# A change to a kernel

A Trainium2 kernel in raw Bass. Each change is traced through the code before it is run; then its result is given, and at the end why.

## The inputs

From the reference program:

~~~python
D_MODEL = 1024
BATCH = 1
SEQ = 512
DEPTH = 1
CHUNK = 64
Q_BLOCK = 128
MIX_WIDTH = D_MODEL
CONV_CH = MIX_WIDTH // 2
CONV_K = 31
N_HEADS = 8
V_HEAD_DIM = (MIX_WIDTH - CONV_CH) // N_HEADS
QK_NOPE_DIM = 64
QK_ROPE_DIM = 32
QK_HEAD_DIM = QK_NOPE_DIM + QK_ROPE_DIM
Q_LORA_RANK = D_MODEL // 4
KV_LORA_RANK = D_MODEL // 8
ROPE_THETA = 10000.0
IN_WIDTH = 2 * CONV_CH + Q_LORA_RANK + KV_LORA_RANK + QK_ROPE_DIM
N_GROUPS = 4
EXPERTS_PER_GROUP = 8
N_EXPERTS = N_GROUPS * EXPERTS_PER_GROUP
TOP_K = 2
D_EXPERT = D_MODEL // 4
EPS = 1e-6
DEPTH_2 = 2
HEAD_DIM = 64
SWA_Q_HEADS = 8
SWA_KV_HEADS = 2
SWA_G = SWA_Q_HEADS // SWA_KV_HEADS
DSA_Q_HEADS = 8
DSA_KV_HEADS = 1
DSA_G = DSA_Q_HEADS // DSA_KV_HEADS
IDX_HEADS = 8
IDX_DIM = 32
TOPK_MAX = 256
WINDOW = 128
BLOCK = 128
PLE_DIM = 256
MIX_WIDTH_2 = (SWA_Q_HEADS + DSA_Q_HEADS) * HEAD_DIM
D_FF = -(-(8 * D_MODEL) // (3 * 256)) * 256
DN_ALPHA = (2 * DEPTH_2) ** 0.25
DN_BETA = (8 * DEPTH_2) ** -0.25
NEG = -1e30
def setup_inputs(seed=0):
    out = dict(first_inputs(seed))
    for name, value in second_inputs(seed + 1).items():
        if name != "x":
            out[name + "_2"] = value
    return out
def setup_inputs(seed=0):
    import zlib
    import numpy as np
    out = dict(_drawn_inputs(seed))
    spreads = {}
    factors = {'b_ada': 4.89,
     'norm_mix': 8.0,
     'conv_b': 8.0,
     'conv_ln_g': 8.0,
     'conv_ln_b': 8.0,
     'q_a_norm': 8.0,
     'kv_a_norm': 8.0,
     'q_norm': 8.0,
     'k_norm': 8.0,
     'norm_ffn': 7.461,
     'b_group': 64.0,
     'b_expert': 8.0,
     'attn_sinks_2': 8.0,
     'idx_k_g_2': 64.0,
     'idx_k_b_2': 64.0}
    for name, (base, spread) in spreads.items():
        noise = np.random.default_rng([zlib.crc32(name.encode()), seed]).standard_normal(out[name].shape)
        drawn = base * np.exp(spread * noise) if base else spread * noise
        out[name] = __import__('jax').numpy.asarray(drawn.astype(out[name].dtype))
    for name, factor in factors.items():
        out[name] = (out[name] * factor).astype(out[name].dtype)
    return out
~~~

## The kernel

This version passes the check below. Parts that the changes do not touch are left out, as marked.

~~~python
from contextlib import ExitStack
import numpy as np
import concourse.bass as bass
from concourse import mybir
P = 128
F32, F32R, BF16, I32 = mybir.dt.float32, mybir.dt.float32r, mybir.dt.bfloat16, mybir.dt.int32
ALU = mybir.AluOpType
ACT = mybir.ActivationFunctionType
AX = mybir.AxisListType.X
S, D = 512, 1024
T, C8 = S // P, D // P
CONV, TAPS = 512, 31
# ... lines 13 to 21 left out
NE = NG * EPG
FE = D // 4
EPS, LN_EPS = 1e-6, 1e-5
NEG = -1e30
HD = 64
FF = 2816
FC = FF // P
PLE = 256
KTOP = 128
LAYERS = 2
# ... lines 32 to 38 stand in the diff
CREDIT = 4
M_CREDIT = 8
THETA = 10000.0
TWO_PI = [6.28125, 0.0019350051879882812, 3.0199159819567e-07]
DN_SLOTS = 6
ROUND = 12582912.0
QA, KA, VA, QB, KB, VB, QI, KI, WI = 0, 512, 640, 768, 1280, 1344, 1408, 1664, 1696
IN_CUTS = [(QI, IN2), (QA, KA), (KA, QB), (QB, KB), (KB, QI)]
TURNED = [("qi", 0), ("qi", 1), ("ki", 0), ("qa", 0), ("qa", 1), ("qa", 2), ("qa", 3), ("ka", 0), ("ka", 1),
          ("kb", 0), ("qb", 0), ("qb", 1), ("qb", 2), ("qb", 3)]
WINDOWED = [*range(1, T), 0]
# ... lines 50 to 57 left out
class Banks:
    def __init__(self, before=None):
        self.before = before or [0] * 8
# ... lines 61 to 63 left out
    def take(self, key, bank=None, among=8):
        if bank is None:
            bank = self.next % among
            self.next = bank + 1
        self.where[key] = (bank, self.uses[bank])
        self.uses[bank] += 1
class Chain:
    def __init__(self, eng, sem):
        self.eng, self.sem, self.n = eng, sem, 0
# ... lines 73 to 83 left out
def plan_first():
# ... lines 85 to 99 left out
        for half in range(2):
# ... lines 101 to 113 left out
    for t in range(T):
        b.take(("o", t), bank=6 + t % 2)
# ... lines 116 to 124 left out
        for half in range(2):
# ... lines 126 to 136 left out
def plan_layer(before):
    b = Banks(before)
    for t in range(T):
        for half in range(2):
# ... lines 141 to 159 left out
    for n, (kind, t, h) in enumerate(UNITS):
        if h == 0:
            b.take(("o", kind, t), bank=6 + (n // 8) % 2)
        b.take(("s", kind, t, h), bank=n % 4)
        if n < T - 2:
            b.take(("in", n + 2, 4), bank=7)
        b.take(("pT", kind, t, h), bank=4 + n % 2)
        if n in TURN_AT:
            b.take(TURNED[TURN_AT[n]], bank=7)
# ... lines 169 to 172 left out
        for half in range(2):
# ... lines 174 to 180 left out
        for half in range(2):
            b.take(("pp", t, half))
    for half in range(2):
        b.take(("x1T", T - 1, half))
    for t in range(T):
        for half in range(2):
            b.take(("pg", t, half))
    for t in range(T):
        for half in range(2):
            b.take(("dn", t, half), bank=2 * t + half)
    return b
def split_product(pe, ps, x, w, start, stop):
    xh, xl = x
    wh, wl = w
    pe.matmul(ps, xh, wh, start=start, stop=False)
    pe.matmul(ps, xh, wl, start=False, stop=False)
    return pe.matmul(ps, xl, wh, start=False, stop=stop)
def build(nc, i, out, stop=None):
    ctx = ExitStack()
    with ctx:
        arena = ctx.enter_context(nc.sbuf_tensor("arena", [P, ARENA], F32))
        origin = nc.sbuf_base - 4 * ARENA
        def part(name, off, *shape, dt=F32R):
            ap = nc.alloc_sbuf_tensor_at(name, [P, int(np.prod(shape))], dt, offset=origin + 4 * off)[:]
            if len(shape) == 2:
                return ap.rearrange("p (a b) -> p a b", a=shape[0])
            if len(shape) == 3:
                return ap.rearrange("p (a b c) -> p a b c", a=shape[0], b=shape[1])
            return ap
        def at(off, *shape, dt=F32):
            n = int(np.prod(shape))
            ap = arena[:, off:off + n]
            if dt == BF16:
                ap = arena[:, off:off + n // 2].bitcast(BF16)
            elif dt == I32:
                ap = ap.bitcast(I32)
            if len(shape) == 2:
                return ap.rearrange("p (a b) -> p a b", a=shape[0])
            if len(shape) == 3:
                return ap.rearrange("p (a b c) -> p a b c", a=shape[0], b=shape[1])
            if len(shape) == 4:
                return ap.rearrange("p (a b c d) -> p a b c d", a=shape[0], b=shape[1], c=shape[2])
            return ap
        cursor = [0]
        def new(*shape, dt=F32):
            o = cursor[0]
            n = int(np.prod(shape))
            cursor[0] += (n + 1) // 2 if dt == BF16 else n
            cursor[0] += cursor[0] % 2
            return at(o, *shape, dt=dt)
        def sem(name):
            return ctx.enter_context(nc.semaphore(name))
        bank = [ctx.enter_context(nc.psum_tensor(f"bank{n}", [P, 512], F32)) for n in range(8)]
# ... lines 234 to 250 left out
        first_small = cursor[0]
# ... lines 252 to 276 left out
        end_small, cursor[0] = cursor[0], first_small
# ... lines 278 to 291 left out
        assert cursor[0] <= end_small
        cursor[0] = end_small
        gate_a = new(D)
        gate_f = new(D)
        cursor[0] += -cursor[0] % 8
        X = new(T, D)
        H = new(T, D)
        HT = new(C8, S)
        base = cursor[0]
        rt0 = base
        ada_w = [at(base, C8, 512), at(base + 4096, C8, 512)]
        w_out = at(base, C8, D)
        off = base + 8192
# ... lines 305 to 338 left out
        xtmp = at(off + 1024, 2, 512)
        off += 2048
        assert off <= ARENA, off
        H0 = cursor[0] - C8 * S - T * D
        Q = at(H0, T, NH, QK)
# ... lines 344 to 361 stand in the diff
            ap = at(off, *shape, dt=dt)
            off += int(np.prod(shape))
            assert off <= ARENA, off
            return ap
        L = route(T, NG + NE)
        ramp = route(NE)
        slot0 = route(NE)
        ids_i = route(T, 2, dt=I32)
        ids = route(T, 2)
        gred = route(T, 4)
        geq = route(T, NG)
        gexp = route(T, NG)
        gsel = route(T, NG)
        ML = route(T, NE)
        tmp32 = route(T, NE)
        OH = [route(T, NE) for _ in range(2)]
        MM = route(T, NE)
        wts = route(T, 2)
        ered = route(T, 8)
        rank = route(T, NE)
        cnt = route(NE)
        pre = [route(NE) for _ in range(2)]
        off_e = route(NE)
        win_f = route(T, NE)
        win = route(T * NE + 2, dt=I32)
        rounds_f = route(4)
        rounds = route(2, dt=I32)
        dest_f = route(2, T, 2)
        dest = route(2, T, 2, dt=I32)
# ... lines 391 to 396 stand in the diff
        o = offB
        for a, b in IN_CUTS[1:]:
            w_in2.append(at(o, C8, b - a))
            o += C8 * (b - a)
        assert FC * S <= C8 * rest
# ... lines 402 to 409 left out
        pg_hi = part("w_pg_hi", offB, C8, D)
# ... lines 411 to 415 left out
        gu_lo = [part("gate_up_lo0", offB + C8 * rest, 2, C8, P), part("gate_up_lo1", H0, 2, C8, P)]
        HT_hi = part("ht_hi", H0 + T * D, C8, S)
        a_hi = [part(f"product_hi{n}", H0 + 2 * D + n * S, S) for n in range(2)]
        a_lo = [part(f"product_lo{n}", H0 + 3 * D + n * S, S) for n in range(2)]
        o = offB + C8 * IN2
        w_o2 = at(o, C8, D)
        gu_hi = [part(f"gate_up_hi{n}", o + 4 * D + n * 2 * D, 2, C8, P) for n in range(2)]
        dn_hi1, dn_lo1 = part("down_hi1", o + 4 * D, D), part("down_lo1", o + 5 * D, D)
        lnin_g = at(o, D)
        lnin_b = at(o + D, D)
        gu = [part(f"gate_up_whole{n}", o + n * 2 * D, 2, C8, P, dt=F32) for n in range(2)]
        o += C8 * D
        PJ = at(o, T, IN2)
        HT_lo = part("ht_lo", o, C8, S)
        SF = at(o + C8 * S, 2, S)
        o += T * IN2
        w_pg = part("w_pg_whole", o, C8, D, dt=F32)
        pg_lo = part("w_pg_lo", o, C8, D)
        w_dn = part("down_whole", o, DN_SLOTS, D, dt=F32)
        dn_hi = [part("down_hi0", o + DN_SLOTS * D, D), dn_hi1]
        dn_lo = [part("down_lo0", o + (DN_SLOTS + 1) * D, D), dn_lo1]
# ... lines 437 to 443 left out
        rt = H.rearrange("p t n -> p (t n)").rearrange("p (k n) -> p k n", k=4)
        O2 = at(H0, 2, T, 512)
        PLB = H
        lnG, lnB = gate_a, gate_f
        KD = gate_a.rearrange("p (t g n d) -> p t g n d", t=T, g=2, n=2)
# ... lines 449 to 452 left out
        class Use:
            def __init__(self, banks):
                self.b = banks
            def begin(self, pe, key, i=0):
# ... lines 457 to 459 left out
                return bank[n]
            def full(self, ins, key):
                ins.then_inc(bank_full[self.b.where[key][0]], 1)
            def read(self, eng, key, i=0):
                n, u = self.b.where[key]
                eng.wait_ge(bank_full[n], self.b.before[n] + u + 1 + i * self.b.uses[n])
                return bank[n]
# ... lines 467 to 471 left out
            def all_evacuated(self, eng, keys, i=0):
                last = {self.b.where[key][0]: key for key in sorted(keys, key=lambda k: self.b.where[k][1])}
                for key in last.values():
# ... lines 475 to 528 left out
        s_ediff = sem("expert_difference")
        s_masks = sem("expert_masks")
        s_dest = sem("destinations")
        s_fill = sem("slot_table_filled")
        s_slots = sem("slot_table_scattered")
        s_slotin = sem("slot_table_loaded")
# ... lines 535 to 543 stand in the diff
        m_atc = sem("product_copied")
        m_y = sem("down_done")
        m_ya = sem("down_copied_a")
        m_yb = sem("down_copied_b")
        m_st = [sem(f"rows_stored{n}") for n in range(4)]
        SCATTERED = 32
# ... lines 550 to 601 left out
        def apart(eng):
            eng.sem_inc(s_apart, 1)
# ... lines 604 to 616 left out
        def _(sp):
# ... lines 618 to 630 left out
            sp.dma_start(w_kv, i["w_kv_b"][0]).then_inc(s_wq, 16)
            for j in range(4, 12):
                load_ada(j)
            for n in (10, 11):
                u1.evacuated(sp, ("ada", n))
            sp.dma_start(w_out[:, 0:4], i["w_out"][0, 0:512].rearrange("(m p) n -> p m n", p=P)).then_inc(s_wout, 16)
# ... lines 637 to 651 stand in the diff
            for n in range(4):
                sp.wait_ge(m_st[n], SCATTERED)
            for g in range(2):
                for q in range(T):
# ... lines 656 to 674 stand in the diff
                sp.dma_start(Yin[:, t], expert_rows[2 * t * P:2 * (t + 1) * P].rearrange("(p k) n -> p k n", k=2)).then_inc(s_yin[t], 16)
            sp.wait_ge(b_free, 1)
            sp.dma_start(lnin_g, i["ln_in_g_2"].partition_broadcast(P)).then_inc(s_lnin, 16)
            sp.dma_start(lnin_b, i["ln_in_b_2"].partition_broadcast(P)).then_inc(s_lnin, 16)
            with sp.Fori(0, LAYERS) as l:
                def of(name):
                    return i[name][bass.ds(l, 1)]
# ... lines 682 to 708 left out
                with sp.Fori(0, FC // 2) as it:
                    for s in range(2):
                        sp.wait_ge(f_lo, l * FC + it * 2 + s - 2 + 1 + CREDIT)
                        for k in range(2):
                            sp.dma_start(gu[s][:, k], of("w_gu_2").rearrange("a (p c) (k f n) -> k f (a p) c n", c=C8, k=2, n=P)
                                         [k, bass.ds(it * 2 + s, 1)].rearrange("f p c n -> (f p) c n")).then_inc(d_gu[s], 16)
# ... lines 715 to 729 left out
        small = [
# ... lines 731 to 745 left out
            (gate_a, i["b_ada"][0, 2 * D:3 * D].partition_broadcast(P)),
# ... lines 747 to 751 left out
        def _(pool):
# ... lines 753 to 765 left out
            own.mark(pool.affine_select(ident, ident, [[-1, P]], ALU.not_equal, 1.0, base=0, channel_multiplier=1))
            own.mark(pool.affine_select(before_me, before_me, [[1, P]], ALU.is_gt, 0.0, base=0, channel_multiplier=-1))
            own.mark(pool.memset(chunk_mask[0:CHUNK, CHUNK:P], NEG))
            own.mark(pool.affine_select(own_mask, own_mask, [[-1, P]], ALU.is_ge, NEG, base=0, channel_multiplier=1))
            own.mark(pool.affine_select(prev_mask, prev_mask, [[1, P]], ALU.is_gt, NEG, base=0, channel_multiplier=-1))
# ... lines 771 to 782 left out
            own.mark(pool.iota(ramp, [[-1, NE]], base=NE, channel_multiplier=0, allow_small_or_imprecise_dtypes=True))
            own.mark(pool.iota(slot0, [[S, NE]], base=0, channel_multiplier=0, allow_small_or_imprecise_dtypes=True))
            own.mark(pool.iota(ids, [[2 * P, T], [1, 2]], base=0, channel_multiplier=2, allow_small_or_imprecise_dtypes=True))
            own.mark(pool.memset(slots_f, 1e6))
            own.settle()
            pool.memset(XsT[:, :, 2 * S:], 0.0).then_inc(s_pad, 1)
# ... lines 789 to 794 left out
            for t in range(T):
                for k in range(2):
                    pool.indirect_dma_start(slot_table, bass.IndirectOffsetOnAxis(dest[:, 1, t, k:k + 1], 0),
                                            ids[:, t, k:k + 1], None).then_inc(s_slots, 16)
            for t in range(T):
                for k in range(2):
                    pool.indirect_dma_start(sorted_rows, bass.IndirectOffsetOnAxis(dest[:, 0, t, k:k + 1], 0),
                                            H[:, t], None).then_inc(m_st[t], 16)
            u1.evacuated(pool, ("slots",))
            last_row = pool.to_reg(2 * S - 1)
            n_rounds = pool.value_load(rounds[0:1, 0:1], min_val=1, max_val=ROUNDS)
            with pool.Fori(0, n_rounds) as r:
                with pool.Fori(0, NE // 4) as it:
                    own.restart()
                    for s in range(4):
                        n = r * NE + it * 4 + s
                        pool.wait_ge(m_st[s], SCATTERED + 16 * (r * (NE // 4) + it))
                        own.link(pool.tensor_copy(idx_now[:, s:s + 1], slots_i[:, bass.ds((it * 4 + s) * ROUNDS + r, 1)]))
                        pool.wait_ge(m_ya, n + 1 + M_CREDIT)
                        pool.wait_ge(m_yb, n + 1 + M_CREDIT)
                        apart(pool)
                        pool.indirect_dma_start(expert_rows, bass.IndirectOffsetOnAxis(idx_now[:, s:s + 1], 0), Y[:, s], None,
# ... lines 817 to 825 left out
            with pool.Fori(0, LAYERS) as l:
# ... lines 827 to 836 left out
        def _(act):
# ... lines 838 to 847 left out
            for j in range(4):
                ps = u1.read(act, ("ada", j))
                u1.free(act.copy(mod_row0[:, j * 512:(j + 1) * 512], ps[:]), ("ada", j))
# ... lines 851 to 860 left out
            for t in range(T):
                ps = u1.read(act, ("lat", t))
                u1.free(act.copy(LATB[:, t], ps[:, 0:LAT]), ("lat", t))
# ... lines 864 to 869 left out
            for t in range(T):
                for half in range(2):
                    hs = slice(4 * half, 4 * half + 4)
                    ps = u1.read(act, ("q", t, half))
                    u1.free(act.copy(Q[:, t, hs], ps[:, 0:384].rearrange("p (h d) -> p h d", d=QK)), ("q", t, half))
                    ps = u1.read(act, ("kv", t, half))
                    kv = ps[:].rearrange("p (h d) -> p h d", d=NOPE + VD)
                    own.mark(act.copy(K[:, t, hs, 0:NOPE], kv[:, :, 0:NOPE]))
                    u1.free(act.copy(V[:, t, 256 * half:256 * half + 256].rearrange("p (h d) -> p h d", d=VD),
                                     kv[:, :, NOPE:]), ("kv", t, half))
            for j in range(4, 10):
                ps = u1.read(act, ("ada", j))
                dst = gate_part[:, j - 4] if j < 6 else mod_row1[:, (j - 6) * 512:(j - 5) * 512]
                u1.free(act.copy(dst, ps[:]), ("ada", j))
            act.wait_ge(s_hss, 1)
            act.activation(hr, hss, ACT.Sqrt).then_inc(s_hstd, 1)
            for j in (10, 11):
                ps = u1.read(act, ("ada", j))
                u1.read(act, ("gate_row", j - 6))
                u1.free(act.copy(gate_part[:, j - 10], ps[:]), ("ada", j))
            for h in range(NH):
                ps = u1.read(act, ("qT", h))
                u1.free(act.copy(QT[0:QK, h], ps[0:QK, :]), ("qT", h))
# ... lines 893 to 904 left out
            for j in range(4):
                ps = u1.read(act, ("oT", j))
                u1.free(act.copy(mixT[:, 4 + j], ps[:]), ("oT", j))
# ... lines 908 to 917 left out
            for t in range(T):
                act.wait_ge(s_x1, t + 1)
                act.activation(H[:, t], X[:, t], ACT.Square, accum_out=ss[:, t:t + 1]).then_inc(s_ss2, 1)
            for c in range(0, C8, 2):
                ps = u1.read(act, ("h2T", c))
                u1.free(act.activation(HT[:, c], ps[:], ACT.Identity, bias=mod[:, 2, c:c + 1],
                                       scale=mod[:, 3, c:c + 1]), ("h2T", c))
            act.wait_ge(s_gdiff, 1)
# ... lines 926 to 941 stand in the diff
                act.wait_ge(m_at, n + 1 + M_CREDIT)
                act.wait_ge(m_y, n - 2 + 1 + M_CREDIT)
                act.copy(AT[:, s % 2], bank[2 + s % 2][:, 0:2 * P].rearrange("p (c m) -> p c m", c=2)).then_inc(m_atc, 1)
            def copy_y(n, it, s):
                act.wait_ge(m_y, n + 1 + M_CREDIT)
                act.wait_ge(m_st[s], SCATTERED + 16 * it)
                act.copy(Y[:, s, 512:], bank[5 + 2 * (s % 2)][:]).then_inc(m_yb, 1)
# ... lines 949 to 965 stand in the diff
                act.activation(Yin[:, t, 1], Yin[:, t, 1], ACT.Copy, scale=wts[:, t, 1:2]).then_inc(s_w1, 1)
            act.sem_inc(f_s, CREDIT)
            act.sem_inc(f_hi, CREDIT)
            with act.Fori(0, LAYERS) as l:
                own.restart()
                def take_in(t, j):
                    a, b = IN_CUTS[j]
                    ps = u2.read(act, ("in", t, j), l)
                    u2.free(act.copy(PJ[:, t, a:b], ps[:, 0:b - a]), ("in", t, j))
                def take_turned(key, dst):
                    ps = u2.read(act, key, l)
                    u2.free(act.copy(dst, ps[:]), key)
                def take_tile(kind, t):
                    for half in range(2):
                        ps = u2.read(act, (kind, t, half), l)
                        u2.free(act.copy(HT[:, 4 * half:4 * half + 4, t * P:(t + 1) * P], ps[:].rearrange("p (c m) -> p c m", c=4)),
                                (kind, t, half))
                def split_x1(t):
                    for half in range(2):
                        ps = u2.read(act, ("x1T", t, half), l)
                        y_xhi.inc(act.copy(HT_hi[:, 4 * half:4 * half + 4, t * P:(t + 1) * P], ps[:].rearrange("p (c m) -> p c m", c=4)))
                def gate_up_high(it, s):
                    n = l * FC + it * 2 + s
                    act.wait_ge(d_gu[s], 32 * (l * (FC // 2) + it + 1))
                    act.wait_ge(f_g, n - 2 + 1 + CREDIT)
                    act.copy(gu_hi[s], gu[s]).then_inc(f_hi, 1)
                def ff_silu(it, s):
# ... lines 993 to 995 left out
                    act.activation(SF[:, s], bank[2 * s][:], ACT.Silu).then_inc(f_s, 1)
                def down_high(f):
# ... lines 998 to 1000 left out
                    act.copy(dn_hi[f % 2], w_dn[:, f % DN_SLOTS])
                    act.wait_ge(f_a, l * FC + f + 1 + CREDIT)
                    y_dhi.inc(act.copy(a_hi[f % 2], aT[:, f]))
# ... lines 1004 to 1027 left out
                def take_pt(n):
                    kind, t, h = UNITS[n]
                    w = width(n)
                    if n >= 3:
                        weighted2(act, n - 3, l)
                    ps = u2.read(act, ("pT", kind, t, h), l)
                    u2.free(act.copy(PT2[:, n % 3, 0:w], ps[:, 0:w]), ("pT", kind, t, h))
# ... lines 1035 to 1040 stand in the diff
                    ps = u2.read(act, ("s", kind, t, h), l)
                    u2.free(act.activation(Pr2[:, n % 4, 0:w], ps[:, 0:w], ACT.Exp, bias=nmx2[:, kk, t, h:h + 1],
# ... lines 1043 to 1050 stand in the diff
                    if kind == "a" and h == 7:
                        y_sinkd.wait(act, l, WINDOWED.index(t) + 1)
                        y_sinke.inc(act.activation(es2[:, t], es2[:, t], ACT.Exp))
                for n in range(len(UNITS) - 3, len(UNITS)):
                    take_pt(n)
                for j in range(C8):
# ... lines 1057 to 1060 left out
                for c in range(C8):
                    y_ghi.inc(act.copy(pg_hi[:, c], w_pg[:, c]))
# ... lines 1063 to 1070 left out
                gate_up_high(0, 0)
# ... lines 1072 to 1081 left out
                with act.Fori(0, FC // 2 - 1) as it:
                    gate_up_high(it, 1)
                    ff_silu(it, 0)
                    gate_up_high(it + 1, 0)
                    ff_silu(it, 1)
                gate_up_high(FC // 2 - 1, 1)
# ... lines 1088 to 1095 left out
        def _(dve):
# ... lines 1097 to 1104 left out
            def angles(cos, sin, blk, f0, n):
# ... lines 1106 to 1110 left out
                for part in TWO_PI:
                    own.link(dve.scalar_tensor_tensor(sin, cos, -part, sin, ALU.mult, ALU.add))
# ... lines 1113 to 1124 left out
            for t in range(T):
                dve.tensor_scalar(H[:, t], X[:, t], rstd[:, t:t + 1], None, ALU.mult).then_inc(s_xhat, 1)
# ... lines 1127 to 1175 left out
            for j in (4, 5):
                ps = u1.read(dve, ("gate_row", j))
                g = gate_a[:, (j % 2) * 512:(j % 2 + 1) * 512]
# ... lines 1179 to 1181 left out
            for n, (B, g) in enumerate(((Q, qn_g), (K, kn_g))):
# ... lines 1183 to 1195 left out
                own.mark(dve.tensor_tensor(x1, r[0], r[1], ALU.subtract))
# ... lines 1197 to 1217 left out
            def take_pt(n):
                t, h = divmod(n, NH)
                if n >= 3:
                    weighted(dve, n - 3)
                ps = u1.read(dve, ("pT", t, h))
                u1.free(dve.tensor_copy(PT[:, n % 3, 0:(t + 1) * P], ps[:, 0:(t + 1) * P]), ("pT", t, h))
# ... lines 1224 to 1229 left out
            for n in range(T * NH + 3):
# ... lines 1231 to 1235 left out
                if 2 <= n < T * NH + 2:
                    take_pt(n - 2)
# ... lines 1238 to 1249 left out
            for t in range(T):
                if t:
                    dve.wait_ge(s_x1, t)
                for half in range(2):
                    cs = slice(512 * half, 512 * half + 512)
                    ps = u1.read(dve, ("mix", t, half))
                    u1.free(dve.tensor_tensor(xtmp[:, half], ps[:], gate_a[:, cs], ALU.mult), ("mix", t, half))
                for half in range(2):
                    cs = slice(512 * half, 512 * half + 512)
# ... lines 1259 to 1266 left out
            for t in range(T):
                dve.tensor_scalar(H[:, t], X[:, t], rstd[:, t:t + 1], None, ALU.mult).then_inc(s_xhat2, 1)
# ... lines 1269 to 1289 left out
            dve.tensor_tensor(gexp, GL, wide(ered[:, :, 0], NG), ALU.subtract).then_inc(s_gdiff, 1)
# ... lines 1291 to 1300 left out
            dve.tensor_tensor(ered[:, :, 4], ered[:, :, 2], ered[:, :, 1], ALU.subtract).then_inc(s_ediff, 1)
# ... lines 1302 to 1322 left out
            own.link(dve.tensor_tensor(off_e, pre[k], cnt, ALU.subtract))
# ... lines 1324 to 1330 left out
                own.mark(dve.tensor_scalar(win_f[:, r], off_e, float(r * P), float(2 * S), ALU.add, ALU.min))
                own.mark(dve.tensor_scalar(tmp32[:, r], cnt, float(r * P), None, ALU.is_gt))
            own.settle()
            own.mark(dve.tensor_copy(win[:, 0:T * NE], win_f.rearrange("p t e -> p (t e)")))
            own.mark(dve.memset(win[:, T * NE:], 0))
# ... lines 1336 to 1341 stand in the diff
                for c in range(1, C8, 2):
                    ps = u1.read(dve, ("xsT", g, c))
                    u1.free(dve.tensor_scalar(XsT[:, c, g * S:(g + 1) * S], ps[:], mod[:, 3, c:c + 1], mod[:, 2, c:c + 1],
                                              ALU.mult, ALU.add), ("xsT", g, c))
# ... lines 1346 to 1361 stand in the diff
                dve.tensor_copy(Y[:, s, 0:512], bank[4 + 2 * (s % 2)][:]).then_inc(m_ya, 1)
            n_rounds = dve.value_load(rounds[0:1, 0:1], min_val=1, max_val=ROUNDS)
# ... lines 1364 to 1377 stand in the diff
                for half in range(2):
                    own.mark(dve.bn_stats(bst[:, t, half], X[:, t, 512 * half:512 * half + 512]))
                own.settle()
                return dve.bn_aggr(bag[:, t], bst[:, t])
            def normalise(t, gain, shift, rstd_ready):
                own.link(dve.scalar_tensor_tensor(X[:, t], X[:, t], bag[:, t, 0:1], gain, ALU.subtract, ALU.mult))
                rstd_ready()
                return dve.scalar_tensor_tensor(X[:, t], X[:, t], lrs[:, t:t + 1], shift, ALU.mult, ALU.add)
            for t in range(T):
                dve.wait_ge(s_yin[t], 16)
                dve.wait_ge(s_w1, t + 1)
                own.link(dve.scalar_tensor_tensor(Yin[:, t, 0], Yin[:, t, 0], wts[:, t, 0:1], Yin[:, t, 1], ALU.mult, ALU.add))
                own.link(dve.tensor_tensor(Yin[:, t, 0], Yin[:, t, 0], gate_f, ALU.mult))
                own.link(dve.tensor_tensor(X[:, t], X[:, t], Yin[:, t, 0], ALU.add))
# ... lines 1392 to 1395 left out
            dve.sem_inc(f_a, CREDIT)
            dve.sem_inc(f_lo, CREDIT)
            own.settle()
            with dve.Fori(0, LAYERS) as l:
# ... lines 1400 to 1403 left out
                def rotate(src, dst, cos, sin, heads, half, copies=1):
# ... lines 1405 to 1410 left out
                    for n in range(copies):
                        for k, op, lo in ((0, ALU.subtract, 0), (2, ALU.add, half)):
# ... lines 1413 to 1437 left out
                for t in range(T):
                    own.mark(dve.tensor_scalar(PJ[:, t, KI:KI + IXD], PJ[:, t, KI:KI + IXD], bag[:, t, 0:1], lrs[:, t:t + 1], ALU.subtract, ALU.mult))
# ... lines 1440 to 1518 left out
                def split_x1(t):
                    for half in range(2):
                        ps = u2.read(dve, ("x1T", t, half), l)
                        y_xhi.wait(dve, l, 2 * t + half + 1)
                        place = (slice(None), slice(4 * half, 4 * half + 4), slice(t * P, (t + 1) * P))
                        u2.free(dve.tensor_tensor(HT_lo[place], ps[:].rearrange("p (c m) -> p c m", c=4), HT_hi[place].bitcast(F32), ALU.subtract),
                                ("x1T", t, half))
                def gate_up_low(it, s):
                    dve.wait_ge(f_hi, l * FC + it * 2 + s + 1 + CREDIT)
                    dve.tensor_tensor(gu_lo[s], gu[s], gu_hi[s].bitcast(F32), ALU.subtract).then_inc(f_lo, 1)
                def ff_product(it, s):
                    n = l * FC + it * 2 + s
                    dve.wait_ge(f_s, n + 1 + CREDIT)
                    dst = aT[:, bass.ds(it * 2 + s, 1)].rearrange("p a n -> p (a n)")
                    dve.tensor_tensor(dst, SF[:, s], bank[2 * s + 1][:], ALU.mult).then_inc(f_a, 1)
                def down_low(f):
                    y_dhi.wait(dve, l, f + 1)
                    dve.tensor_tensor(dn_lo[f % 2], w_dn[:, f % DN_SLOTS], dn_hi[f % 2].bitcast(F32), ALU.subtract)
                    y_dlo.inc(dve.tensor_tensor(a_lo[f % 2], aT[:, f], a_hi[f % 2].bitcast(F32), ALU.subtract))
                dve.wait_ge(d_ln1, 32 * (l + 1))
                for t in range(T):
                    for half in range(2):
                        cs = slice(512 * half, 512 * half + 512)
# ... lines 1542 to 1549 left out
                    if t == T - 2:
                        for c in range(C8):
                            y_ghi.wait(dve, l, c + 1)
                            y_glo.inc(dve.tensor_tensor(pg_lo[:, c], w_pg[:, c], pg_hi[:, c].bitcast(F32), ALU.subtract))
                split_x1(T - 1)
                gate_up_low(0, 0)
                n = 0
                for t in range(T):
                    for half in range(2):
                        u2.evacuated(dve, ("pg", t, half), l)
                        cs = slice(512 * half, 512 * half + 512)
# ... lines 1561 to 1566 left out
                with dve.Fori(0, FC // 2 - 1) as it:
                    gate_up_low(it, 1)
                    ff_product(it, 0)
                    gate_up_low(it + 1, 0)
                    ff_product(it, 1)
                gate_up_low(FC // 2 - 1, 1)
# ... lines 1573 to 1579 left out
                dve.sem_inc(a_free, 1)
                own.settle()
                dve.wait_ge(d_ln2, 32 * (l + 1))
                for t in range(T):
                    for half in range(2):
                        cs = slice(512 * half, 512 * half + 512)
# ... lines 1586 to 1592 left out
        def _(pe):
# ... lines 1594 to 1630 left out
            for c in range(C8):
                turn(("hT", c), [H[:, t, c::C8] for t in range(T)])
# ... lines 1633 to 1652 left out
            for t in range(T):
                ts = slice(t * P, (t + 1) * P)
# ... lines 1655 to 1686 left out
            def values(n):
                t, h = divmod(n, NH)
                u1.evacuated(pe, ("pT", t, h))
                ps = u1.begin(pe, ("o", t)) if h == 0 else bank[u1.b.where[("o", t)][0]]
# ... lines 1691 to 1732 left out
            for c in range(C8):
                turn(("h2T", c), [H[:, t, c::C8] for t in range(T)])
            for c in range(C8):
                u1.evacuated(pe, ("h2T", c))
            for t in range(T):
                ps = u1.begin(pe, ("logit", t))
                for c in range(C8):
                    ins = pe.matmul(ps[:, 0:NG + NE], HT[:, c, t * P:(t + 1) * P], w_route[:, c], start=c == 0, stop=c == C8 - 1)
                u1.full(ins, ("logit", t))
            pe.wait_ge(s_masks, 1)
            ps = u1.begin(pe, ("rank",))
            for t in range(T):
                for k in range(t):
                    pe.matmul(ps[:, t * NE:(t + 1) * NE], ones, MM[:, k], start=k == 0, stop=False)
                pe.matmul(ps[:, t * NE:(t + 1) * NE], before_me, MM[:, t], start=t == 0, stop=True)
            for t in range(T):
                ins = pe.matmul(ps[:, T * NE:T * NE + NE], ones, MM[:, t], start=t == 0, stop=t == T - 1)
            u1.full(ins, ("rank",))
            pe.wait_ge(s_slotin, 16)
            turn(("slots",), [slots_f])
            for g in range(2):
# ... lines 1754 to 1784 stand in the diff
            n_rounds = pe.value_load(rounds[0:1, 0:1], min_val=1, max_val=ROUNDS)
            last = pe.snap(n_rounds * (NE // 4) - 1)
            gate_up(0, 0, 0)
            turn_a(0, 0)
# ... lines 1789 to 1804 stand in the diff
            pe.sem_inc(f_g, CREDIT)
            with pe.Fori(0, LAYERS) as l:
                def turn2(key, pieces):
                    ps = u2.begin(pe, key, l)
                    for n, x in enumerate(pieces):
                        ins = pe.transpose(ps[0:x.shape[-1], n * P:(n + 1) * P], x, ident)
# ... lines 1811 to 1855 left out
                def scores(pair):
# ... lines 1857 to 1871 left out
                    for n in pair:
                        kind, t, h = UNITS[n]
                        w = width(n)
                        ps = bank[b2.where[("s", kind, t, h)][0]]
# ... lines 1876 to 1889 left out
                def values(n):
# ... lines 1891 to 1893 left out
                    ps = u2.begin(pe, ("o", kind, t), l) if h == 0 else bank[b2.where[("o", kind, t)][0]]
# ... lines 1895 to 1943 left out
                for t in range(T):
                    for half in range(2):
                        ps = u2.begin(pe, ("pg", t, half), l)
                        for c in range(C8):
                            ts, cs = slice(t * P, (t + 1) * P), slice(512 * half, 512 * half + 512)
                            ins = split_product(pe, ps[:], (HT_hi[:, c, ts], HT_lo[:, c, ts]), (pg_hi[:, c, cs], pg_lo[:, c, cs]),
# ... lines 1950 to 1953 left out
                with pe.Fori(0, FC // 2) as it:
                    for s in range(2):
# ... lines 1956 to 1958 left out
                        for k in range(2):
                            for c in range(C8):
                                ins = split_product(pe, bank[2 * s + k][:], (gu_hi[s][:, k, c], gu_lo[s][:, k, c]),
# ... lines 1962 to 1964 left out
                pe.sem_inc(b_free, 1)
                for f in range(FC):
                    y_dlo.wait(pe, l, f + 1)
                    for t in range(T):
                        for half in range(2):
                            key = ("dn", t, half)
                            ps = u2.begin(pe, key, l) if f == 0 else bank[b2.where[key][0]]
                            ts, cs = slice(t * P, (t + 1) * P), slice(512 * half, 512 * half + 512)
                            ins = split_product(pe, ps[:], (a_hi[f % 2][:, ts], a_lo[f % 2][:, ts]), (dn_hi[f % 2][:, cs], dn_lo[f % 2][:, cs]),
# ... lines 1974 to 1985 left out
    ins = {k: nc.dram_tensor(k, a.shape, mybir.dt.from_np(a.dtype), kind="ExternalInput").ap() for k, a in arrays.items()}
# ... lines 1987 to 1989 left out
~~~

## The check

Each version is built for the chip and then run in the instruction-level simulator with its race detector on. The run must end, and the outputs must be finite and agree with the reference within bounds. A version can fail by a data race, a semaphore race, a deadlock, NaN or inf, wrong values, a read of memory that it has not written, or a refusal by the build. The simulator fills memory that was never written with NaN and refuses most reads of bytes that still belong to an earlier tile.

## Change 1, to the kernel above

~~~diff
--- before.py
+++ after.py
@@ -32,7 +32,7 @@
 ALPHA = (2 * LAYERS) ** 0.25
 IXH, IXD = 8, 32
 IN2 = 1704
-SLOT = C8 * 2 * FE + 2 * D
+GU, DN = C8 * 2 * FE, 2 * D
 XCOLS = 2 * S + P
 ROUNDS = S // P
 ARENA = 53200
@@ -344,18 +344,18 @@
         rope_t = QT.rearrange("p h n -> p (h n)")[:, 0:4 * T * NH * 16].rearrange("p (k n) -> p k n", k=4)
         O = at(H0, T, NH * VD)
         mixT = HT
-        ring = [at(base + n * SLOT, 2, C8, FE) for n in range(4)]
-        ring_d = [at(base + n * SLOT + C8 * 2 * FE, 2, D) for n in range(4)]
-        stage = [at(base + 3 * SLOT, T, D), H]
-        Yin = at(base + 4 * SLOT, T, 2, D)
-        off = base + 4 * SLOT
+        ring = [part(f"expert_gate_up{n}", base + n * GU, 2, C8, FE, dt=F32) for n in range(4)]
+        ring_lo = [part(f"expert_gate_up_lo{n}", base + n * GU, 2, C8, FE) for n in range(4)]
+        ring_d = [at(base + 4 * GU + n * DN, 2, D) for n in range(2)]
+        ring_hi = [part(f"expert_gate_up_hi{n}", base + 4 * GU + 2 * DN + n * (GU // 2), 2, C8 // 2, FE) for n in range(2)]
+        stage = [at(base + 3 * GU, T, D), H]
+        off = base + 5 * GU + 2 * DN
+        Yin = at(off, T, 2, D)
         XsT = at(off, C8, XCOLS)
         off += C8 * XCOLS
-        XW = [at(cursor[0] - C8 * S + n * C8 * P, C8, P) for n in range(2)]
-        off2 = cursor[0] - C8 * S + 2 * C8 * P
-        SG = at(off2, 2, FE)
-        A = at(off2 + 2 * FE, 2, FE)
-        AT = at(off2 + 4 * FE, 2, 2, P)
+        XW_hi = [part(f"window_hi{n}", H0 + T * D + 2 * n * C8 * P, C8, P) for n in range(2)]
+        XW_lo = [part(f"window_lo{n}", H0 + T * D + (2 * n + 1) * C8 * P, C8, P) for n in range(2)]
+        AT = gate_a[:, 0:4 * P].rearrange("p (s c m) -> p s c m", s=2, c=2)
         Y = at(H0, 4, D)
         def route(*shape, dt=F32):
             nonlocal off
@@ -391,6 +391,8 @@
         slots_f = route(P)
         slots_i = route(P, dt=I32)
         idx_now = route(4, dt=I32)
+        SG = route(2, FE)
+        A = route(2, FE)
         offB = base
         rest = IN2 - (IN2 - QI)
         w_in2 = [at(offB + C8 * rest, C8, IN2 - QI)]
@@ -535,9 +537,13 @@
         s_stage = [sem("sorted_rows0"), sem("sorted_rows1")]
         s_rounds = sem("rounds_known")
         s_pad = sem("xs_pad")
-        s_w = [sem(f"expert_weights{n}") for n in range(4)]
-        m_xw = sem("window_copied")
-        m_gu = sem("gate_up_done")
+        s_gu = [sem(f"expert_gate_up_loaded{n}") for n in range(4)]
+        s_dn = [sem(f"expert_down_loaded{n}") for n in range(2)]
+        m_xh = sem("window_high")
+        m_xw = sem("window_split")
+        m_whi = sem("expert_high_parts")
+        m_wlo = sem("expert_low_parts")
+        m_half = sem("gate_up_halves_done")
         m_silu = sem("silu_done")
         m_a = sem("product_done")
         m_at = sem("product_transposed")
@@ -637,15 +643,18 @@
             sp.dma_start(w_out[:, 4:8], i["w_out"][0, 512:1024].rearrange("(m p) n -> p m n", p=P)).then_inc(s_wout, 16)
             sp.dma_start(w_route[:, :, 0:NG], i["w_group"][0].rearrange("(p c) n -> p c n", c=C8)).then_inc(s_wout, 16)
             sp.dma_start(w_route[:, :, NG:], i["w_expert"][0].rearrange("(p c) n -> p c n", c=C8)).then_inc(s_wout, 16)
-            def load_expert(n, s):
+            def load_gate_up(n, s):
                 for k, w in enumerate(("w_gate_e", "w_up_e")):
-                    sp.dma_start(ring[s][:, k], i[w][0][bass.ds(n, 1)].rearrange("a (p c) n -> (a p) c n", c=C8)).then_inc(s_w[s], 16)
-                sp.dma_start(ring_d[s], i["w_down_e"][0][bass.ds(n, 1)].rearrange("a (p c) n -> (a p) c n", c=2)).then_inc(s_w[s], 16)
+                    sp.dma_start(ring[s][:, k], i[w][0][bass.ds(n, 1)].rearrange("a (p c) n -> (a p) c n", c=C8)).then_inc(s_gu[s], 16)
+            def load_down(n, s):
+                sp.dma_start(ring_d[s], i["w_down_e"][0][bass.ds(n, 1)].rearrange("a (p c) n -> (a p) c n", c=2)).then_inc(s_dn[s], 16)
             u1.read(sp, ("oT", 0))
-            load_expert(2, 2)
+            load_gate_up(2, 2)
+            load_down(0, 0)
+            load_down(1, 1)
             u1.read(sp, ("mix", T - 1, 1))
-            load_expert(0, 0)
-            load_expert(1, 1)
+            load_gate_up(0, 0)
+            load_gate_up(1, 1)
             sp.wait_ge(s_x1, T)
             sp.wait_ge(s_slots, 16 * (2 * T))
             sp.dma_start(slots_f, slot_table.rearrange("(q p) o -> q (p o)", p=P)).then_inc(s_slotin, 16)
@@ -656,19 +665,27 @@
                     sp.dma_start(stage[g][:, q], sorted_rows[(T * g + q) * P:(T * g + q + 1) * P]).then_inc(s_stage[g], 16)
             for c in range(C8):
                 u1.evacuated(sp, ("xsT", 0, c))
-            load_expert(3, 3)
+            load_gate_up(3, 3)
+            def refill(n, e, d, s):
+                sp.wait_ge(m_half, 2 * (n - 4) + 2 + 2 * M_CREDIT)
+                load_gate_up(e, s)
+                sp.wait_ge(m_y, n - 4 + 1 + M_CREDIT)
+                load_down(d, s % 2)
             with sp.Fori(1, NE // 4) as it:
                 for s in range(4):
-                    sp.wait_ge(m_y, it * 4 + s - 4 + 1 + M_CREDIT)
-                    load_expert(it * 4 + s, s)
+                    refill(it * 4 + s, it * 4 + s, it * 4 + s - 2, s)
             sp.wait_ge(s_rounds, 1)
             n_rounds = sp.value_load(rounds[0:1, 0:1], min_val=1, max_val=ROUNDS)
             with sp.If(n_rounds > 1):
                 with sp.Fori(1, n_rounds) as r:
-                    with sp.Fori(0, NE // 4) as it:
+                    for s in range(4):
+                        refill(r * NE + s, s, (s - 2) % NE, s)
+                    with sp.Fori(1, NE // 4) as it:
                         for s in range(4):
-                            sp.wait_ge(m_y, r * NE + it * 4 + s - 4 + 1 + M_CREDIT)
-                            load_expert(it * 4 + s, s)
+                            refill(r * NE + it * 4 + s, it * 4 + s, it * 4 + s - 2, s)
+            for s in range(2):
+                sp.wait_ge(m_y, n_rounds * NE - 4 + s + 1 + M_CREDIT)
+                load_down(NE - 2 + s, s)
             for n in range(4):
                 sp.wait_ge(m_st[n], SCATTERED + 16 * (NE // 4) * n_rounds)
             for t in range(T):
@@ -926,16 +943,23 @@
             act.activation(gexp, gexp, ACT.Exp).then_inc(s_gexp, 1)
             act.wait_ge(s_ediff, 1)
             act.activation(ered[:, :, 4], ered[:, :, 4], ACT.Exp).then_inc(s_eexp, 1)
+            def gate_up_high(n, it, s, half):
+                act.wait_ge(s_gu[s], 32 * (it + 1))
+                act.wait_ge(m_half, 2 * (n - 1) + half + 1 + 2 * M_CREDIT)
+                act.copy(ring_hi[half], ring[s][:, :, 4 * half:4 * half + 4]).then_inc(m_whi, 1)
+            act.sem_inc(m_silu, M_CREDIT)
+            act.sem_inc(m_atc, M_CREDIT)
+            act.sem_inc(m_yb, M_CREDIT)
+            act.sem_inc(m_whi, 2 * M_CREDIT)
+            for half in range(2):
+                gate_up_high(0, 0, 0, half)
             for g in range(2):
                 for c in range(0, C8, 2):
                     ps = u1.read(act, ("xsT", g, c))
                     u1.free(act.activation(XsT[:, c, g * S:(g + 1) * S], ps[:], ACT.Identity, bias=mod[:, 2, c:c + 1],
                                            scale=mod[:, 3, c:c + 1]), ("xsT", g, c))
-            act.sem_inc(m_silu, M_CREDIT)
-            act.sem_inc(m_atc, M_CREDIT)
-            act.sem_inc(m_yb, M_CREDIT)
             def silu(n, s):
-                act.wait_ge(m_gu, n + 1 + M_CREDIT)
+                act.wait_ge(m_half, 2 * n + 2 + 2 * M_CREDIT)
                 act.wait_ge(m_a, n - 2 + 1 + M_CREDIT)
                 act.activation(SG[:, s % 2], bank[s % 2][:, 0:FE], ACT.Silu).then_inc(m_silu, 1)
             def copy_at(n, s):
@@ -949,17 +973,24 @@
             act.wait_ge(s_rounds, 1)
             n_rounds = act.value_load(rounds[0:1, 0:1], min_val=1, max_val=ROUNDS)
             last = act.snap(n_rounds * (NE // 4) - 1)
+            gate_up_high(1, 0, 1, 0)
             silu(0, 0)
+            gate_up_high(1, 0, 1, 1)
             copy_at(0, 0)
+            def step(n, g, s, ahead):
+                g2, s2 = (g, s + 2) if s < 2 else (g + 1, s - 2)
+                if ahead:
+                    gate_up_high(n + 2, g2, s2, 0)
+                silu(n + 1, (s + 1) % 4)
+                if ahead:
+                    gate_up_high(n + 2, g2, s2, 1)
+                copy_y(n, g, s)
+                copy_at(n + 1, (s + 1) % 4)
             with act.Fori(0, last) as g:
                 for s in range(4):
-                    silu(g * 4 + s + 1, (s + 1) % 4)
-                    copy_y(g * 4 + s, g, s)
-                    copy_at(g * 4 + s + 1, (s + 1) % 4)
+                    step(g * 4 + s, g, s, True)
             for s in range(3):
-                silu(last * 4 + s + 1, s + 1)
-                copy_y(last * 4 + s, last, s)
-                copy_at(last * 4 + s + 1, s + 1)
+                step(last * 4 + s, last, s, s < 2)
             copy_y(last * 4 + 3, last, 3)
             for t in range(T):
                 act.wait_ge(s_yin[t], 16)
@@ -1035,6 +1066,8 @@
                 for n, (kind, t, h) in enumerate(UNITS):
                     w = width(n)
                     kk = 0 if kind == "a" else 1
+                    if n >= 3:
+                        take_pt(n - 3)
                     y_neg.wait(act, l, n + 1)
                     if n >= 4:
                         u2.evacuated(act, ("pT",) + UNITS[n - 4], l)
@@ -1043,8 +1076,6 @@
                                            scale=HD ** -0.5, accum_out=ls2[:, kk, t, h:h + 1]), ("s", kind, t, h))
                     if n < T - 2:
                         take_in(n + 2, 4)
-                    if n >= 3:
-                        take_pt(n - 3)
                     if n in TURN_AT:
                         key = TURNED[TURN_AT[n]]
                         take_turned(key, turned[key])
@@ -1336,6 +1367,13 @@
             own.link(dve.tensor_reduce(rounds_f, tmp32, AX, ALU.max))
             own.link(dve.tensor_reduce(ered[:, 0, 6:7], rounds_f, AX, ALU.add))
             dve.tensor_copy(rounds[:, 0:1], ered[:, 0, 6:7]).then_inc(s_rounds, 1)
+            def gate_up_low(n, s, half):
+                dve.wait_ge(m_whi, 2 * n + half + 1 + 2 * M_CREDIT)
+                c4 = slice(4 * half, 4 * half + 4)
+                dve.tensor_tensor(ring_lo[s][:, :, c4], ring[s][:, :, c4], ring_hi[half].bitcast(F32), ALU.subtract).then_inc(m_wlo, 1)
+            dve.sem_inc(m_wlo, 2 * M_CREDIT)
+            for half in range(2):
+                gate_up_low(0, 0, half)
             ps = u1.read(dve, ("slots",))
             u1.free(dve.tensor_copy(slots_i, ps[:, 0:P]), ("slots",))
             for g in range(2):
@@ -1346,16 +1384,18 @@
             dve.sem_inc(m_a, M_CREDIT)
             dve.sem_inc(m_ya, M_CREDIT)
             dve.sem_inc(m_xw, M_CREDIT)
+            dve.sem_inc(m_xh, M_CREDIT)
             u1.all_evacuated(dve, [("xsT", g, c) for g in range(2) for c in range(C8)])
             dve.wait_ge(s_pad, 1)
             def window(e, s):
                 w0 = dve.value_load(win[0:1, bass.ds(e, 1)], min_val=0, max_val=2 * S)
-                dve.tensor_copy(XW[s % 2], XsT[:, :, bass.ds(w0, P)]).then_inc(m_xw, 1)
+                dve.tensor_copy(XW_hi[s % 2], XsT[:, :, bass.ds(w0, P)]).then_inc(m_xh, 1)
+                dve.wait_ge(m_xh, e + 1 + M_CREDIT)
+                dve.tensor_tensor(XW_lo[s % 2], XsT[:, :, bass.ds(w0, P)], XW_hi[s % 2].bitcast(F32), ALU.subtract).then_inc(m_xw, 1)
             def product(n, s):
                 dve.wait_ge(m_silu, n + 1 + M_CREDIT)
                 dve.wait_ge(m_at, n - 2 + 1 + M_CREDIT)
                 dve.tensor_tensor(A[:, s % 2], SG[:, s % 2], bank[s % 2][:, FE:], ALU.mult).then_inc(m_a, 1)
-                window(n + 2, s)
             def copy_ya(n, it, s):
                 dve.wait_ge(m_y, n + 1 + M_CREDIT)
                 dve.wait_ge(m_st[s], SCATTERED + 16 * it)
@@ -1364,14 +1404,23 @@
             last = dve.snap(n_rounds * (NE // 4) - 1)
             window(0, 0)
             window(1, 1)
+            gate_up_low(1, 1, 0)
             product(0, 0)
+            gate_up_low(1, 1, 1)
+            window(2, 0)
+            def step(n, g, s, ahead):
+                if ahead:
+                    gate_up_low(n + 2, (s + 2) % 4, 0)
+                product(n + 1, (s + 1) % 4)
+                if ahead:
+                    gate_up_low(n + 2, (s + 2) % 4, 1)
+                window(n + 3, s + 1)
+                copy_ya(n, g, s)
             with dve.Fori(0, last) as g:
                 for s in range(4):
-                    product(g * 4 + s + 1, (s + 1) % 4)
-                    copy_ya(g * 4 + s, g, s)
+                    step(g * 4 + s, g, s, True)
             for s in range(3):
-                product(last * 4 + s + 1, s + 1)
-                copy_ya(last * 4 + s, last, s)
+                step(last * 4 + s, last, s, s < 2)
             copy_ya(last * 4 + 3, last, 3)
             own.settle()
             def stats(t):
@@ -1754,31 +1803,34 @@
                 pe.wait_ge(s_stage[g], 16 * T)
                 for c in range(C8):
                     turn(("xsT", g, c), [stage[g][:, q, c::C8] for q in range(T)])
-            for x in (m_gu, m_at, m_y):
+            for x in (m_half, m_half, m_at, m_y):
                 pe.sem_inc(x, M_CREDIT)
             for g in range(2):
                 for c in range(C8):
                     u1.evacuated(pe, ("xsT", g, c))
             def gate_up(n, it, s):
                 pe.wait_ge(m_xw, n + 1 + M_CREDIT)
-                pe.wait_ge(s_w[s], 48 * (it + 1))
                 pe.wait_ge(m_a, n - 2 + 1 + M_CREDIT)
-                for c in range(C8):
-                    ins = pe.matmul(bank[s % 2][:], XW[s % 2][:, c], ring[s][:, :, c], start=c == 0, stop=c == C8 - 1)
-                ins.then_inc(m_gu, 1)
+                for half in range(2):
+                    pe.wait_ge(m_wlo, 2 * n + half + 1 + 2 * M_CREDIT)
+                    for c in range(4 * half, 4 * half + 4):
+                        ins = split_product(pe, bank[s % 2][:], (XW_hi[s % 2][:, c], XW_lo[s % 2][:, c]),
+                                            (ring_hi[half][:, :, c % 4], ring_lo[s][:, :, c]), c == 0, c == C8 - 1)
+                    ins.then_inc(m_half, 1)
             def turn_a(n, s):
                 pe.wait_ge(m_a, n + 1 + M_CREDIT)
                 pe.wait_ge(m_atc, n - 2 + 1 + M_CREDIT)
                 for c in range(2):
                     ins = pe.transpose(bank[2 + s % 2][:, c * P:(c + 1) * P], A[:, s % 2, c::2], ident)
                 ins.then_inc(m_at, 1)
-            def down(n, s):
+            def down(n, it, s):
                 pe.wait_ge(m_atc, n + 1 + M_CREDIT)
+                pe.wait_ge(s_dn[s % 2], 16 * (2 * it + s // 2 + 1))
                 pe.wait_ge(m_ya, n - 2 + 1 + M_CREDIT)
                 pe.wait_ge(m_yb, n - 2 + 1 + M_CREDIT)
                 for half in range(2):
                     for c in range(2):
-                        ins = pe.matmul(bank[4 + 2 * (s % 2) + half][:], AT[:, s % 2, c], ring_d[s][:, c, 512 * half:512 * half + 512],
+                        ins = pe.matmul(bank[4 + 2 * (s % 2) + half][:], AT[:, s % 2, c], ring_d[s % 2][:, c, 512 * half:512 * half + 512],
                                         start=c == 0, stop=c == 1)
                 ins.then_inc(m_y, 1)
             pe.wait_ge(s_rounds, 1)
@@ -1789,16 +1841,16 @@
             with pe.Fori(0, last) as g:
                 for s in range(3):
                     gate_up(g * 4 + s + 1, g, s + 1)
-                    down(g * 4 + s, s)
+                    down(g * 4 + s, g, s)
                     turn_a(g * 4 + s + 1, s + 1)
                 gate_up(g * 4 + 4, g + 1, 0)
-                down(g * 4 + 3, 3)
+                down(g * 4 + 3, g, 3)
                 turn_a(g * 4 + 4, 0)
             for s in range(3):
                 gate_up(last * 4 + s + 1, last, s + 1)
-                down(last * 4 + s, s)
+                down(last * 4 + s, last, s)
                 turn_a(last * 4 + s + 1, s + 1)
-            down(last * 4 + 3, 3)
+            down(last * 4 + 3, last, 3)
             pe.wait_ge(m_y, n_rounds * NE + M_CREDIT)
             pe.sem_inc(b_free, 1)
             pe.sem_inc(a_free, 1)
~~~

### Trace

**Step 1. Hunks in order.**
- Constants: `SLOT` becomes `GU = 4096`, `DN = 2048` words.
- Layout: `ring`/`ring_lo` (aliased), `ring_d` (2 slots), `ring_hi` (2), `stage[0]`, `Yin`, `XW_hi`/`XW_lo` over HT, `AT` inside `gate_a`.
- `SG` and `A` move to the `route` area.
- Semaphores: `s_w` and `m_gu` go; `s_gu`, `s_dn`, `m_xh`, `m_whi`, `m_wlo`, `m_half` arrive.
- SP: separate gate/up and down loads, `refill`, and two trailing down loads.
- ACT: `gate_up_high`, credits moved earlier, two `gate_up_high` calls ahead of the `xsT` copies, and a `step` loop.
- ACT, second part: `take_pt(n - 3)` moves ahead of the Exp.
- DVE: `gate_up_low`, two calls ahead of the slots copy, split windows, and a `step` loop.
- PE: credits on `m_half` (twice), `m_at`, `m_y`; split products in halves; `down` waits on `s_dn`.

**Step 2. Space and overlap.** The old area was 4 × 6144 = 24576 words. The new one is 5 × 4096 + 2 × 2048 = 24576, so XsT starts where it did. `ring_hi` covers base+20480 to base+24576, just after `ring_d`. `stage[0]` at base+12288 is `ring[3]`, as intended.

The route list adds up to 1780 words before `SG` and `A` and 2804 with them. The end is base + 24576 + 9216 + 2804 = base + 36596. The second part's `w_pg` begins at base + 13632 + 8192 + 6816 = base + 28640 and takes 8192 words, so it ends at base + 36832. That printed allocation already reaches further, so the growth of 1024 words sets no new high mark. The absolute base lies in left-out lines.

**Step 3. Windows.** `XW_hi[0]`, `XW_lo[0]`, `XW_hi[1]` and `XW_lo[1]` sit at HT+0, +1024, +2048 and +3072, 1024 words each: exactly HT's 4096. Is `window(n+3)` too early for slot (n+1)%2? `product(n+1)` precedes it and waits on `m_silu`. `silu(n+1)` waits on `m_half >= 2(n+1)+2+16`, after both halves of the PE reads. For e=0 the wait is `m_xh >= 9`, met by 8 + 1; that closes the high-to-low read on DVE. The last e is 32·rounds+1, inside `win`'s T·NE+2 for 4 rounds.

**Step 4. Operand legality.** All six operands of `split_product` are F32R parts written by ACT or DVE. `ring_hi[half][:, :, c % 4]` is [128, 2, 256], 512 columns, one bank. Start is at c=0 only and stop at c=7 only, so the group spans both halves correctly. `AT` stays F32 against an F32 `ring_d`.

**Step 5. Weight ring steady state.** For n=4: `refill` waits on `m_half >= 2*0+2+16 = 18`, expert 0's two halves, then overwrites `ring[0]`. The down load of expert 2 into slot 0 waits on `m_y >= 0+1+8 = 9`, which is `down(0)` done. PE `down(2)` has it=0, s=2 and waits on `s_dn[0] >= 16*(0+1+1) = 32`: the second load. `down(31)` has it=7, s=3 and waits for 16·16 = 256; slot 1 gets 1 initial load, 14 in refills (n=5..31 odd) and 1 trailing, 16 in all. Counts agree.

**Step 6. Who grants the first `m_half`?** The name is new, so every use stands in the diff. Increments: `for x in (m_half, m_half, m_at, m_y): pe.sem_inc(x, M_CREDIT)` and `ins.then_inc(m_half, 1)` in `gate_up`. Both are on PE. The credit line comes after
`for c in range(C8): turn(("xsT", g, c), ...)` for g = 0 and 1. So `m_half` is 0 until PE has issued all 16 `xsT` turns.

**Step 7. ACT's first use.** Before its `xsT` loop ACT runs `gate_up_high(0, 0, 0, half)`. Half 0 first waits on `s_gu[0] >= 32`, met by SP's two loads of expert 0. It then waits on `m_half >= 2*(0-1)+0+1+16 = 15`. Half 1 needs 16. ACT's own early `sem_inc` lines cover `m_silu`, `m_atc`, `m_yb` and `m_whi`, not `m_half`. ACT therefore stands until PE is past every `xsT` turn.

**Step 8. Can PE get past them without ACT?** Each turn takes four 128-column pieces, 512 fp32 columns. The Trainium skill's PSUM page gives 8 banks of 2 KiB per partition, 512 fp32 each, so each turn fills one. Sixteen turns cannot be held in eight banks without release. The even-c tiles are released only by ACT's `u1.free(act.activation(XsT[:, c, ...]))`, placed after `gate_up_high(0, ...)`. The body of `begin` is left out; its stated bookkeeping (`uses`, `before`) exists to hold a bank's next use until the previous one is released. PE must then stop at the first `xsT` key whose bank still holds an unreleased tile, at the latest the ninth.

**Step 9. Does DVE relieve it?** DVE runs `gate_up_low(0, 0, 0)` before its own copies, with `m_whi >= 0+0+1+16 = 17`. ACT has given 16; the 17th comes with the copy ACT cannot reach. DVE thus also stands, and neither the slots tile nor any odd-c `xsT` tile is released. No tile of the sixteen is evacuated by anyone.

The cycle: ACT waits on PE's credit, PE on bank releases, and the releases sit behind ACT's wait and DVE's wait on ACT. Engine streams do not skip a waiting instruction, so nothing breaks it.

**Step 10. Is there another route?** SP's `load_gate_up(3, 3)` waits for `xsT` group 0 to be evacuated, so it stops too. Pool stops at `u1.evacuated(pool, ("slots",))`. Neither increments `m_half`. All depends on values fixed in the code, not on timing or input.

**Step 11. Remaining places.** `AT` in `gate_a`: the last first-part readers are DVE's mix multiplies, before `s_x1`, which ACT has waited on for all T tiles. `ring_hi[half]` reuse is held by `m_half` for n-1, and the in-place `ring_lo` write by `m_whi`. The moved `take_pt(n - 3)` depends on PE's order in left-out lines; it lies after the stall.

**Step 12. Forecast.** The layout, parities and counts hold. The one fault is the placement of PE's `m_half` credit after turns that need ACT, while ACT needs that credit before serving them. It is met on every schedule, before any expert product. A deadlock is expected.

Verdict before the run: it deadlocks (chance of passing: 3 in 100).

### Result

The version deadlocked.

~~~text
DeadlockException: Deadlock detected!
simulate(): machine quiescent with 25 timeline(s) still parked — deadlock:
  core 0 I-1426: parked on SemWait { wait: SyncWait { sync_type: semaphore, id: 180, ant_name: Some("gate_up_halves_done"), wait_mode: sem_ge_imm, wait_value: Some(15), wait_reg: None }, receive_overhead_ns: 8 }
  core 0 I-151: parked on SemWait { wait: SyncWait { sync_type: semaphore, id: 112, ant_name: Some("bank_free4"), wait_mode: sem_ge_imm, wait_value: Some(23), wait_reg: None }, receive_overhead_ns: 0 }
  core 0 I-4252: parked on SemWait { wait: SyncWait { sync_type: semaphore, id: 178, ant_name: Some("expert_high_parts"), wait_mode: sem_ge_imm, wait_value: Some(17), wait_reg: None }, receive_overhead_ns: 7 }
[cut]
~~~

## Why change 1 failed

Another version passed the same check. Against the failing version:

~~~diff
--- before.py
+++ after.py
@@ -38,6 +38,7 @@
 ARENA = 53200
 CREDIT = 4
 M_CREDIT = 8
+D_CREDIT = 32
 THETA = 10000.0
 TWO_PI = [6.28125, 0.0019350051879882812, 3.0199159819567e-07]
 DN_SLOTS = 6
@@ -1788,6 +1789,11 @@
                 for c in range(C8):
                     ins = pe.matmul(ps[:, 0:NG + NE], HT[:, c, t * P:(t + 1) * P], w_route[:, c], start=c == 0, stop=c == C8 - 1)
                 u1.full(ins, ("logit", t))
+            pe.sem_inc(m_half, 2 * M_CREDIT)
+            pe.sem_inc(m_at, M_CREDIT)
+            pe.sem_inc(m_y, M_CREDIT)
+            for x in s_dn:
+                pe.sem_inc(x, D_CREDIT)
             pe.wait_ge(s_masks, 1)
             ps = u1.begin(pe, ("rank",))
             for t in range(T):
@@ -1803,8 +1809,6 @@
                 pe.wait_ge(s_stage[g], 16 * T)
                 for c in range(C8):
                     turn(("xsT", g, c), [stage[g][:, q, c::C8] for q in range(T)])
-            for x in (m_half, m_half, m_at, m_y):
-                pe.sem_inc(x, M_CREDIT)
             for g in range(2):
                 for c in range(C8):
                     u1.evacuated(pe, ("xsT", g, c))
@@ -1825,7 +1829,7 @@
                 ins.then_inc(m_at, 1)
             def down(n, it, s):
                 pe.wait_ge(m_atc, n + 1 + M_CREDIT)
-                pe.wait_ge(s_dn[s % 2], 16 * (2 * it + s // 2 + 1))
+                pe.wait_ge(s_dn[s % 2], 16 * (2 * it + s // 2 + 1) + D_CREDIT)
                 pe.wait_ge(m_ya, n - 2 + 1 + M_CREDIT)
                 pe.wait_ge(m_yb, n - 2 + 1 + M_CREDIT)
                 for half in range(2):
~~~

ACT now runs `gate_up_high(0, 0, 0, half)` ahead of its `xsT` copies. Half 0 waits for `m_half >= 2*(0-1)+0+1+16 = 15`. The credit that supplies this, `for x in (m_half, m_half, m_at, m_y): pe.sem_inc(x, M_CREDIT)`, stands after PE's sixteen `xsT` turns.

Each turn fills one of eight banks. Even columns are released by ACT behind its wait. Odd columns and the slots tile are released by DVE behind `gate_up_low(0, 0, 0)`, which needs `m_whi >= 17`. ACT has given 16, and the next increment is the blocked copy.

The message shows two waits of the ring, I-1426 on `gate_up_halves_done` at 15 and I-4252 on `expert_high_parts` at 17, and beside them I-151 on `bank_free4` at 23. The lines shown do not name the engine of I-151. Its number is below the one on ACT's wait, and the code builds the SP and Pool streams before ACT's, so it is likely one of their `evacuated` waits on a tile that nobody has released. PE's own wait is not among the lines shown.

Before the change, the PE credit stood in the same place, but ACT's first wait on it, in `silu(0, 0)`, came after ACT's `xsT` copies.

The repair adds `pe.sem_inc(m_half, 2 * M_CREDIT)` after the logits and removes the late loop. The count is then 16 before the slots turn and the `xsT` turns, enough for 15 and for half 1's 16. This is a cure; the `s_dn` credits in the same hunk are not part of it.

The deciding rule comes from the code: an in-order stream cannot issue the increment that its own blocked wait depends on. A chip would hang too, since no increment outside the ring exists.

The trace in hindsight. The forecast was right. Steps 6 to 9 decided it, and the message prints the same 15 and 17.



Step 8 rests on the left-out body of `begin`; the parked wait on `bank_free4` shows that a bank was not released, but the lines shown do not print PE's own wait. Step 2's absolute base, and step 11's remarks on the last readers of `gate_a` and on PE's order around the moved `take_pt(n - 3)`, also rest on left-out lines. The deadlock settles neither of step 11's remarks. The passing version keeps those lines unchanged, which clears them in the simulator only. No second fault was named.

To carry over. When the first use of a credited semaphore is moved earlier on one engine, check that the engine granting the credit reaches its `sem_inc` without needing anything that the moved wait now holds back, such as PSUM bank releases.
